# A change to a kernel

A Trainium2 kernel in raw Bass. Each change is traced through the code before it is run; then its result is given, and at the end why.

## The inputs

From the reference program:

~~~python
D_MODEL = 1024
BATCH = 1
SEQ = 256
DEPTH = 2
N_A = DEPTH // 2
N_B = DEPTH - N_A
CONV_W = 3
HEAD_DIM = 64
N_HEADS = D_MODEL // HEAD_DIM
N_KV_HEADS = 4
GROUP = N_HEADS // N_KV_HEADS
WINDOW = 128
BLOCK = 128
ROT_DIM = HEAD_DIM // 4
ROPE_THETA = 500000.0
D_FF = ((8 * D_MODEL // 3 + 255) // 256) * 256
EPS = 1e-6
NEG = -1e30
N_MIXERS = 2
DN_HEADS = 8
DN_HEAD_DIM = 128
DN_DIM = DN_HEADS * DN_HEAD_DIM
DN_CONV = 4
DN_CHUNK = 64
DN_IN = 4 * DN_DIM + 2 * DN_HEADS
MB_HEADS = 8
MB_HEAD_DIM = D_MODEL // MB_HEADS
MB_DIM = MB_HEADS * MB_HEAD_DIM
MB_BLOCK = 256
MB_TOPK = 3
MB_QCHUNK = 16
D_FF_2 = 4 * D_MODEL
RMS_EPS = 1e-6
N_DN_LAYERS = (DEPTH + 1) // 2
N_MB_LAYERS = DEPTH // 2
_drawn_inputs = setup_inputs
def setup_inputs(seed=0):
    out = dict(first_inputs(seed))
    for name, value in second_inputs(seed + 1).items():
        if name != "x":
            out[name + "_2"] = value
    return out
def setup_inputs(seed=0):
    import zlib
    import numpy as np
    out = dict(_drawn_inputs(seed))
    spreads = {}
    factors = {'b_sinks': 3.48,
     'mix_norm_g_2': 5.634,
     'mlp_norm_g_2': 11.23,
     'dn_out_norm_g_2': 8.0,
     'final_norm_g_2': 7.666}
    for name, (base, spread) in spreads.items():
        noise = np.random.default_rng([zlib.crc32(name.encode()), seed]).standard_normal(out[name].shape)
        drawn = base * np.exp(spread * noise) if base else spread * noise
        out[name] = __import__('jax').numpy.asarray(drawn.astype(out[name].dtype))
    for name, factor in factors.items():
        out[name] = (out[name] * factor).astype(out[name].dtype)
    return out
~~~

## The kernel

This version passes the check below. Parts that the changes do not touch are left out, as marked.

~~~python
from contextlib import ExitStack
import concourse.bass as bass
from concourse import mybir
ALU = mybir.AluOpType
ACT = mybir.ActivationFunctionType
F32 = mybir.dt.float32
F32R = mybir.dt.float32r
U8 = mybir.dt.uint8
X = mybir.AxisListType.X
P = 128
T = 256
NT = T // P
D = 1024
KC = D // P
FF = 2816
NF = FF // P
FF2 = 4096
NM = FF2 // P
# ... lines 19 to 24 left out
NHD = 8
SW_SCALE = HD ** -0.5
MB_SCALE = DH ** -0.5
RING = 6
RAW = 3
AHEAD = 4
BODY = RING
U_MIX = 0
U_MIXO = U_MIX + 3 * KC
U_FF = [U_MIXO + KC, 0]
U_KV = U_FF[0] + 3 * NF
U_Q = U_KV + 4
U_O = U_Q + KC
U_FF[1] = U_O + KC
U_DN = U_FF[1] + 3 * NF
U_DNO = U_DN + 4 * NHD
U_MLP = [U_DNO + KC, 0]
U_MB = U_MLP[0] + 2 * NM
U_MBV = U_MB + 2 * NHD
# ... lines 44 to 47 left out
G_A, G_F0, G_F1, G_KV, G_B, G_X0, G_X1, G_M0, G_M1 = [KC * n for n in range(9)]
G_CONV = 9 * KC
C_ID, C_INCL, C_STRICT, C_NEG, C_ONE = [P * n for n in range(5)]
# ... lines 51 to 56 left out
DN_STRAIGHT = 3 * BODY
W_SG, W_HX = 0, 3 * T
W_CSB, W_CU, W_Y = 6 * T, 8 * T, 10 * T
W_QTOK, W_QT, W_KDUP, W_KT, W_V, W_RT = 0, 2048, 4096, 5120, 6144, 6656
W_S, W_PT = 7168, 7168 + 3 * 768
W_MQK, W_MV = 0, 4096
W_QKV, W_Z, W_GRP = 0, 24 * T, 32 * T
# ... lines 64 to 72 stand in the diff
        CORE_BODY += [("pe", f"zT{_l - 1}"), ("dve", f"zT{_l - 1}_copy")]
    CORE_BODY += [("pe", f"d{_l}"), ("dve", f"x{_l}" if _l < LEVELS - 1 else "z_last")]
# ... lines 75 to 84 stand in the diff
    mine = [(s, k) for e, s, k in CORE_ORDER if e == engine]
    return mine.index((step, g)) + 1
def val(static, i, per):
    return static if i is None else i * per + static
def turns(eng, first, n, body, step):
    whole = n // body
    if whole > 1:
        with eng.Fori(0, whole) as i:
            for js in range(first, first + body):
                step(js, i)
        first, n = first + whole * body, n - whole * body
    for js in range(first, first + n):
        step(js, None)
def build(nc, a, out):
    ctx = ExitStack()
    with ctx:
        def sb(name, shape, dt=F32):
            return ctx.enter_context(nc.sbuf_tensor(name, shape, dt))
        def sem(name):
            return ctx.enter_context(nc.semaphore(name))
        w_raw = sb("w_raw", [P, RAW, 1024])
        w_hi = sb("w_hi", [P, RING, 1024], F32R)
        w_lo = sb("w_lo", [P, RING, 1024], F32R)
        h = sb("h", [P, NT, D])
        xh, xl = sb("xh", [P, KC, T], F32R), sb("xl", [P, KC, T], F32R)
        yh, yl = sb("yh", [P, KC, T], F32R), sb("yl", [P, KC, T], F32R)
# ... lines 111 to 117 stand in the diff
        lmask = sb("lmask", [P, 2 * LEVELS, P], U8)
        rows = work[0:96, W_CBUF:W_CBUF + 2 * P].rearrange("p (a n) -> p a n", a=2)
        wba = work[:, W_CBUF + 2 * P:W_CBUF + 3 * P].rearrange("p (k n) -> p k n", k=KC)
        gT = sb("gT", [P, 96])
        cT = sb("cT", [P, 96])
        og = sb("og", [P, 1])
        wba_split = sb("wba_split", [P, KC, 2, 16], F32R)
        sinks = sb("sinks", [P, NH])
        dtb, alog = sb("dtb", [P, NHD]), sb("alog", [P, NHD])
        sums = sb("sums", [P, 52])
        means = sb("means", [P, 52])
        rstd = sb("rstd", [P, 52])
# ... lines 130 to 139 left out
        qkss = sb("qkss", [P, 4, 16])
        pair = sb("pair", [P, 12, 16])
        oss = sb("oss", [P, 3, 16])
        acc = ctx.enter_context(nc.psum_tensor("acc", [P, 4, 512], F32))
        hp = ctx.enter_context(nc.psum_tensor("hp", [P, 4, 512], F32))
        ident = const[:, C_ID:C_ID + P]
        landed = [sem(f"landed{s}") for s in range(RAW)]
        hi_ready, lo_ready, unit_used = sem("hi_ready"), sem("lo_ready"), sem("unit_used")
        x_loaded, early_loaded, late_loaded, masks_loaded = (
            sem("x_loaded"), sem("early_loaded"), sem("late_loaded"), sem("masks_loaded"))
# ... lines 150 to 159 stand in the diff
            sem("c_copied"), sem("pad_zero"), sem("cu_step"), sem("y_ready"))
        act_done, hid_mul, hid_hi, hid_ready = (
            sem("act_done"), sem("hid_mul"), sem("hid_hi"), sem("hid_ready"))
        kv_copied, q_copied = sem("kv_copied"), sem("q_copied")
        rot_mul, rot_done, k_dup = sem("rot_mul"), sem("rot_done"), sem("k_dup")
        kT_ps, kT_copied, qT_ps, qT_copied = sem("kT_ps"), sem("kT_copied"), sem("qT_ps"), sem("qT_copied")
        sc_done, s_made, mx_done, nm_ready = sem("sc_done"), sem("s_made"), sem("mx_done"), sem("nm_ready")
        dsk_ready, p_ready, pt_ps, pt_ready = sem("dsk_ready"), sem("p_ready"), sem("pt_ps"), sem("pt_ready")
# ... lines 168 to 174 stand in the diff
            sem("conv_in"), sem("conv_first"), sem("conv_step"), sem("conv_silu"))
        z_ready, qk_sq, qk_ps = sem("z_ready"), sem("qk_sq"), sem("qk_ps")
        gc_ps = sem("gc_ps")
        core = {"pe": sem("core_tensor"), "act": sem("core_scalar"),
                "dve": sem("core_vector"), "pool": sem("core_pool")}
        def wk(at, n):
            return work[:, at:at + n]
        def small_psum(slot):
            return hp[:, slot, 0:T]
# ... lines 184 to 187 left out
        def core_buf(g, name):
# ... lines 189 to 194 left out
            at = W_GRP + ((g % 2) * 9 + where[name]) * 512
# ... lines 196 to 200 left out
        def out_psum(half, t):
            return (acc if half == 0 else hp)[:, t, :].rearrange("p (k n) -> p k n", k=4)
# ... lines 203 to 206 left out
        def per_pair(row, g):
            return pair[:, row, 4 * g:4 * g + 4].unsqueeze(2).broadcast_to([P, 4, P])
        def core_wait(eng, engine, step, g):
            eng.wait_ge(core[engine], core_value(engine, step, g))
        def wait_unit(eng, us, i=None):
# ... lines 212 to 220 stand in the diff
        @block.sync
        def _(sp_):
# ... lines 223 to 238 stand in the diff
                    .then_inc(late_loaded, 16)
                sp_.dma_start(sinks[:, :], a["b_sinks"].broadcast_to([P, NH])).then_inc(late_loaded, 16)
                sp_.dma_start(dtb[:, :], a["dn_dt_bias_2"].broadcast_to([P, NHD])).then_inc(late_loaded, 16)
                sp_.dma_start(alog[:, :], a["dn_a_log_2"].broadcast_to([P, NHD])).then_inc(late_loaded, 16)
            def load_gpost(p):
                vector = [a["a_post_norm"], a["ffn_post_norm"][0:1], a["b_post_norm"],
                          a["ffn_post_norm"][1:2], a["final_norm_g_2"].rearrange("(a d) -> a d", a=1)][p]
                if p >= 2:
                    sp_.wait_ge(h_new, 4 * (p - 2) + 4)
                sp_.dma_start(gpost[:, p % 2, :], vector.broadcast_to([P, D])).then_inc(gpost_loaded[p % 2], 16)
            def load(us, i, src, k):
                if us >= RAW or i is not None:
                    sp_.wait_ge(lo_ready, val(us - RAW + 1, i, BODY))
# ... lines 252 to 320 left out
            for t in range(NT):
                sp_.wait_ge(out_ready, t + 1)
                sp_.dma_start(out[0, t * P:(t + 1) * P, :], xn[:, t, :]).then_inc(stored, 16)
            sp_.wait_ge(stored, 16 * NT)
        @block.gpsimd
        def _(pool):
# ... lines 327 to 329 left out
            def pre(n, t):
# ... lines 331 to 337 left out
            def post(m, t):
                e = 2 * m + t
                c = 36 + 2 * e
                pool.wait_ge(post_sq, 2 * e + 2)
                nc.gpsimd.tensor_scalar(means[:, c:c + 1], sums[:, c:c + 1], sums[:, c + 1:c + 2], EPS,
                                        ALU.add, ALU.add).then_inc(post_mean, 1)
                pool.wait_ge(post_mean, e + 1)
                nc.gpsimd.tensor_tensor(rstd[:, c:c + 1], means[:, c:c + 1], half_neg[:, 0:1], ALU.pow) \
                    .then_inc(post_rstd, 1)
# ... lines 347 to 359 left out
            for e, step, g in CORE_ORDER:
# ... lines 361 to 365 left out
                    ins = nc.gpsimd.tensor_tensor(core_buf(g, "gs"), each(const[:, C_STRICT:C_STRICT + P]),
                                                  per_pair(3, g), ALU.mult)
                elif step == "decmask":
                    core_wait(pool, "act", "dec", g)
# ... lines 370 to 386 left out
        def _(act):
            def split(us, i=None):
                if us >= N_UNITS:
                    return
                act.wait_ge(landed[us % RAW], val(16 * (us // RAW + 1), i, 16 * BODY // RAW))
                if us >= RING or i is not None:
                    act.wait_ge(unit_used, val(us - RING + 1, i, BODY))
                nc.scalar.activation(w_hi[:, us % RING, :], w_raw[:, us % RAW, :], ACT.Copy).then_inc(hi_ready, 1)
            def splits(u0, n):
                for u in range(u0, u0 + n):
                    split(u + AHEAD)
            def pre_square(n, t):
                for half in range(2):
                    c = 4 * n + 2 * t + half
                    if n == 0:
                        act.wait_ge(x_loaded, 16)
                    else:
                        wait_h(act, n, t, half)
# ... lines 405 to 421 stand in the diff
                act.wait_ge(xf_ready, n_hi[0])
                nc.scalar.activation(hi[:, 4 * half:4 * half + 4, t * P:(t + 1) * P],
                                     xf[:, n_hi[0] % 2, :].rearrange("p (k n) -> p k n", k=4), ACT.Copy) \
                    .then_inc(xhi_ready, 1)
            def norm(n, post, his=None):
                his = his or [xh]
                if post:
                    for t in range(NT):
# ... lines 430 to 448 stand in the diff
                split(us + AHEAD, i)
                split(us + AHEAD + 1, i)
                wait_unit(act, us, i)
                if js >= 2 or i is not None:
                    act.wait_ge(y_ready, val(js - 1, i, 2))
                nc.scalar.activation(wk(W_CSB + (js % 2) * T, T), mix_psum(js, 0), ACT.Copy).then_inc(c_copied, 1)
                split(us + AHEAD + 2, i)
# ... lines 456 to 480 left out
            def relu2(layer):
                u0, cb = U_MLP[layer], 2 * NF + NM * layer
                def relu(js, i, unit):
                    wait_unit(act, unit, i)
                    act.wait_ge(hid_mul, val(cb + js - 2, i, 3))
# ... lines 486 to 500 left out
            def heads(first, n, scale, sink):
# ... lines 502 to 514 left out
                def pt_copy(k):
# ... lines 516 to 519 left out
                    nc.scalar.activation(pt_buf(i), hp[:, 0:2, 0:384], ACT.Copy).then_inc(pt_ready, 1)
# ... lines 521 to 525 left out
                for m in range(4):
                    half, t = m // 2, m % 2
                    act.wait_ge(oT_ps, (0 if sink else 4) + m + 1)
                    nc.scalar.activation(xh[:, 4 * half:4 * half + 4, t * P:(t + 1) * P], out_psum(half, t), ACT.Copy) \
                        .then_inc(oT_hi, 1)
            swiglu(0)
            norm(2, True, [xh, yh])
            splits(U_KV, 4)
            for t in range(NT):
                wait_unit(act, U_Q - 1)
                nc.scalar.activation(wk(W_KDUP + t * 512, 512).rearrange("p (g c n) -> p g c n", g=4, c=2)[:, :, 0, :],
                                     acc[:, 2 + t, 0:256].rearrange("p (g n) -> p g n", g=4), ACT.Copy)
                nc.scalar.activation(wk(W_V + t * 256, 256), acc[:, 2 + t, 256:512], ACT.Copy).then_inc(kv_copied, 1)
# ... lines 539 to 545 stand in the diff
                                     ACT.Copy).then_inc(q_copied, 1)
            for t in range(NT):
                act.wait_ge(kT_ps, t + 1)
                nc.scalar.activation(wk(W_KT, 1024).rearrange("p (g n) -> p g n", g=4)[:, :, t * P:(t + 1) * P],
                                     hp[:, 2 + t, :].rearrange("p (g n) -> p g n", g=4), ACT.Copy).then_inc(kT_copied, 1)
            for t in range(NT):
                for half in range(2):
                    act.wait_ge(qT_ps, 2 * t + half + 1)
                    nc.scalar.activation(
                        wk(W_QT + half * 1024, 1024).rearrange("p (g n) -> p g n", g=4)[:, :, t * P:(t + 1) * P],
                        hp[:, 2 * t + half, :].rearrange("p (g n) -> p g n", g=4), ACT.Copy).then_inc(qT_copied, 1)
# ... lines 557 to 569 left out
            def conv(js, i):
# ... lines 571 to 577 left out
                nc.scalar.activation(wk(c + 3, T), small_psum(js % 3), ACT.Copy).then_inc(conv_in, 1)
# ... lines 579 to 583 left out
            def silu(js, i):
                act.wait_ge(conv_step, val(3 * (js + 1), i, 3 * BODY))
                at = val(W_QKV + js * T, i, BODY * T)
# ... lines 587 to 593 left out
            for js in range(DN_STRAIGHT, 24):
                conv(js, None)
                if js - DN_STRAIGHT < 4:
                    part = js - DN_STRAIGHT
# ... lines 598 to 610 left out
            for e, step, g in CORE_ORDER:
# ... lines 612 to 615 left out
                if step == "dec":
                    core_wait(act, "pe", "decay", g)
                    if g >= 2:
                        core_wait(act, "pe", "oT", g - 2)
                    ins = nc.scalar.activation(buf("decI"), bank(2), ACT.Exp)
                elif step == "knT_copy":
                    core_wait(act, "pe", "knT", g)
                    if g >= 2:
                        core_wait(act, "dve", "yl", g - 2)
# ... lines 625 to 628 left out
                elif step == "x_copy":
                    core_wait(act, "pe", "xT", g)
                    core_wait(act, "dve", "kd", g)
# ... lines 632 to 654 left out
            def qk_copy(js, i):
                split(U_MB + js + AHEAD, i)
                wait_unit(act, U_MB + js, i)
                nc.scalar.activation(work[:, bass.ds(val(W_MQK + js * T, i, BODY * T), T)], small_psum(js % 3),
                                     ACT.Copy).then_inc(mb_copied, 1)
            turns(act, 0, 16, BODY, qk_copy)
# ... lines 661 to 667 stand in the diff
                                     ACT.Copy).then_inc(mbv_copied, 1)
            heads(NH // 2, NHD // 2, MB_SCALE, False)
            splits(U_MBO, KC)
            norm(7, False)
            relu2(1)
# ... lines 673 to 675 left out
        def _(dve):
            def split(us, i=None):
                if us >= N_UNITS:
                    return
                dve.wait_ge(hi_ready, val(us + 1, i, BODY))
                nc.vector.tensor_tensor(w_lo[:, us % RING, :], w_raw[:, us % RAW, :],
                                        w_hi[:, us % RING, :].bitcast(F32), ALU.subtract).then_inc(lo_ready, 1)
# ... lines 683 to 686 left out
            def pre(n, gains):
                for gain, hi, lo in gains:
                    for t in range(NT):
                        for half in range(2):
                            n_f = n_hi[0] + half + 1
                            dve.wait_ge(xT_ps, 4 * n + 2 * t + half + 1)
                            if n_f > 2:
                                dve.wait_ge(xT_ready, n_f - 2)
                            nc.vector.tensor_tensor(
# ... lines 696 to 698 left out
                                ALU.mult).then_inc(xf_ready, 1)
                        for half in range(2):
                            n_hi[0] += 1
                            at = (slice(None), slice(4 * half, 4 * half + 4), slice(t * P, (t + 1) * P))
                            dve.wait_ge(xhi_ready, n_hi[0])
                            nc.vector.tensor_tensor(
                                lo[at], xf[:, n_hi[0] % 2, :].rearrange("p (k n) -> p k n", k=4),
                                hi[at].bitcast(F32), ALU.subtract).then_inc(xT_ready, 1)
            def post(m):
                dve.wait_ge(gpost_loaded[m % 2], 16 * (m // 2 + 1))
                for t in range(NT):
                    e = 2 * m + t
                    for half in range(2):
                        cols = slice(512 * half, 512 * half + 512)
                        dve.wait_ge(post_sq, 2 * e + half + 1)
                        nc.vector.tensor_tensor(xn[:, t, cols], acc[:, 2 * t + half, :], gpost[:, m % 2, cols],
                                                ALU.mult).then_inc(post_tmp, 1)
                    dve.wait_ge(post_tmp, 2 * e + 2)
                    dve.wait_ge(post_rstd, e + 1)
                    for half in range(2):
                        at = (slice(None), t, slice(512 * half, 512 * half + 512))
                        nc.vector.scalar_tensor_tensor(out=h[at], in0=xn[at], scalar=rstd[:, 36 + 2 * e:37 + 2 * e],
# ... lines 721 to 728 stand in the diff
            nc.vector.tensor_copy(gT[:, :], acc[:, 0, 0:96])
            nc.vector.tensor_copy(cT[:, :], acc[:, 1, 0:96]).then_inc(gains_ready, 1)
# ... lines 731 to 738 stand in the diff
                for n in range(3):
                    split(us + AHEAD + n, i)
                cu = wk(W_CU, T + 2)
                y = wk(W_Y + (js % 2) * T, T)
                def tap(w):
                    return gT[:, bass.ds(val(G_CONV + w * KC + js, i, 2), 1)]
# ... lines 745 to 766 left out
            def hidden(js, i, cb, ring, up_bank, unit):
# ... lines 768 to 771 left out
                nc.vector.tensor_tensor(hx, hp[:, up_bank, 0:T], sg, ALU.mult).then_inc(hid_mul, 1)
# ... lines 773 to 777 left out
            def swiglu(layer):
                u0, cb = U_FF[layer], NF * layer
# ... lines 780 to 792 left out
            def relu2(layer):
                u0, cb = U_MLP[layer], 2 * NF + NM * layer
# ... lines 795 to 821 left out
            def heads(first, n, sink):
                def scores(k):
# ... lines 824 to 829 left out
                    ps = acc[:, 2 * (i % 2):2 * (i % 2) + 2, 0:384]
# ... lines 831 to 878 left out
            def out_T(hi, lo, s):
                for n in range(4):
                    half, t = n // 2, n % 2
                    at = (slice(None), slice(4 * half, 4 * half + 4), slice(t * P, (t + 1) * P))
# ... lines 883 to 897 left out
            for t in range(NT):
                dve.wait_ge(kv_copied, t + 1)
                kd = wk(W_KDUP + t * 512, 512).rearrange("p (g c n) -> p g c n", g=4, c=2)
                rotary(t, kd[:, :, 0, :], t, NKV)
                dve.wait_ge(rot_done, 2 * (t + 1))
                nc.vector.tensor_copy(kd[:, :, 1, :], kd[:, :, 0, :]).then_inc(k_dup, 1)
# ... lines 904 to 939 left out
            th = lambda v: v.rearrange("p (h t) -> p h t", t=2)
# ... lines 941 to 982 left out
            for e, step, g in CORE_ORDER:
# ... lines 984 to 987 left out
                if step == "kscale":
                    core_wait(dve, "pe", "kvT", g)
# ... lines 990 to 993 left out
                elif step == "kd":
                    core_wait(dve, "dve", "kscale", g)
                    ins = nc.vector.tensor_tensor(buf("kd"), buf("kn"), per_pair(5, g), ALU.mult)
                elif step == "attn":
                    core_wait(dve, "pe", "scores", g)
                    core_wait(dve, "pool", "decmask", g)
                    ins = nc.vector.tensor_tensor(buf("attnT"), bank(2), buf("decI"), ALU.mult)
                elif step == "b":
                    ins = nc.vector.tensor_tensor(buf("B"), bank(3), buf("decS"), ALU.mult)
                elif step == "z0":
                    core_wait(dve, "act", "z_init", g)
                    core_wait(dve, "dve", "b", g)
                    ins = nc.vector.copy_predicated(buf("Z"), level(0, 1), buf("B"))
                elif step[0] == "x":
                    n = int(step[1:])
                    core_wait(dve, "pe", f"d{n}", g)
# ... lines 1010 to 1042 left out
                elif step == "y":
                    core_wait(dve, "pe", "oT", g)
# ... lines 1045 to 1051 left out
                else:
                    core_wait(dve, "dve", "yh", g)
# ... lines 1054 to 1079 left out
        def _(pe):
            mm = nc.tensor.matmul
            def take(us, i=None):
                pe.wait_ge(lo_ready, val(us + 1, i, BODY))
            def feature_chunk(us, i, ps, hi, lo):
                take(us, i)
                wh = w_hi[:, us % RING, :].rearrange("p (k n) -> p k n", k=KC)
                wl = w_lo[:, us % RING, :].rearrange("p (k n) -> p k n", k=KC)
                for k in range(KC):
                    mm(ps, wh[:, k, :], hi[:, k, :], start=(k == 0), stop=False)
                    mm(ps, wh[:, k, :], lo[:, k, :], start=False, stop=False)
# ... lines 1091 to 1129 stand in the diff
            def pre(n, sets=1):
# ... lines 1131 to 1159 stand in the diff
            pe.wait_ge(gains_ready, 1)
            pre(0)
            def mixer(js, i):
                us = U_MIX + 3 * js
                if js >= 2 or i is not None:
# ... lines 1165 to 1167 left out
                for kind in range(2 if js == 0 and i is None else 0, 3):
                    feature_chunk(us + kind, i, mix_psum(js, kind), xh, xl)
            for js in range(2):
                mixer(js, None)
            turns(pe, 2, KC - 2, 2, mixer)
            project_out(U_MIXO, yh, yl, y_ready, lambda k: max(k + 1, KC - 1))
            pre(1)
            def down(us, i, js, cb, ring, first=False):
                pe.wait_ge(hid_ready, val(cb + js + 1, i, ring))
# ... lines 1177 to 1183 stand in the diff
                    for n in range(2):
                        feature_chunk(us + n, i, hp[:, 2 * (js % 2) + n, 0:T], xh, xl)
                def step(js, i):
                    us = u0 + 2 + 3 * js
                    gate_up(us, i, js + 1)
                    down(us + 2, i, js, cb, 2, first=(js == 0))
                first_pair(u0, [hp[:, n, 0:T] for n in range(2)])
# ... lines 1191 to 1194 left out
            def relu2(layer):
                u0, cb = U_MLP[layer], 2 * NF + NM * layer
# ... lines 1197 to 1206 left out
            def heads(first, n, sink):
# ... lines 1208 to 1214 left out
                def scores(k):
# ... lines 1216 to 1218 left out
                    if not sink and k < NT:
                        pe.wait_ge(mbv_copied, k + 1)
                    for hd in range(2):
                        q, key = qk(2 * k + hd)
                        ps = acc[:, 2 * (i % 2) + hd, :]
# ... lines 1224 to 1258 left out
                for k in range(n + 3):
# ... lines 1260 to 1267 left out
                    if k == n + 1:
                        pe.wait_ge(s_made, first + n)
                        turn_out(0, first + n // 2)
                u0, base = (U_O, 0) if sink else (U_MBO, 4)
                for k in range(KC - 3):
                    pe.wait_ge(oT_ready, base + (2 if k < 4 else 4))
# ... lines 1274 to 1280 stand in the diff
                us = U_KV + n
                take(us)
                pe.wait_ge(xT_ready, pre.ready - 5 + n // 2)
                for kk in range(2):
                    k, cols = 2 * n + kk, slice(512 * kk, 512 * kk + 512)
                    for t in range(NT):
                        rows_ = slice(t * P, (t + 1) * P)
                        mm(acc[:, 2 + t, :], xh[:, k, rows_], w_hi[:, us % RING, cols], start=(k == 0), stop=False)
                        mm(acc[:, 2 + t, :], xh[:, k, rows_], w_lo[:, us % RING, cols], start=False, stop=False)
                        ins = mm(acc[:, 2 + t, :], xl[:, k, rows_], w_hi[:, us % RING, cols], start=False, stop=(k == KC - 1))
                ins.then_inc(unit_used, 1)
            take(U_Q)
            pe.wait_ge(xT_ready, pre.ready - 1)
            row_tile(U_Q, 0, yh[:, 0, :], yl[:, 0, :], True, False)
            pe.wait_ge(kv_copied, NT)
            row_tile(U_Q, 1, yh[:, 0, :], yl[:, 0, :], True, False).then_inc(unit_used, 1)
# ... lines 1297 to 1303 stand in the diff
                    at = W_KDUP + t * 512 + g * P
                    ins = nc.tensor.transpose(hp[:, 2 + t, g * P:(g + 1) * P], wk(at, P), ident)
                ins.then_inc(kT_ps, 1)
            for t in range(NT):
                pe.wait_ge(rot_done, 2 * (2 + t + 1))
                if t == 1:
                    pe.wait_ge(kT_copied, NT)
                for half in range(2):
                    for k in range(4):
                        at = W_QTOK + t * D + (4 * half + k) * P
# ... lines 1314 to 1320 left out
            def gate_inputs(t):
                pe.wait_ge(wba_step, 2)
                pe.wait_ge(xT_ready, pre.ready)
                ps = acc[:, 0, 32 * t:32 * t + 32]
# ... lines 1325 to 1335 left out
            def row_sums(part):
                pe.wait_ge(qk_sq, part + 1)
# ... lines 1338 to 1363 left out
            for e, step, g in CORE_ORDER:
# ... lines 1365 to 1378 left out
                elif step == "decay":
                    core_wait(pe, "pool", "gs", g)
# ... lines 1381 to 1384 left out
                    for p in pairs:
                        ins = mm(bank(2)[:, p, :], buf("gs")[:, p, :], const[:, C_INCL:C_INCL + P], start=True, stop=True)
                elif step == "knT":
                    core_wait(pe, "dve", "kscale", g)
                    for p in pairs:
                        nc.tensor.transpose(bank(0)[:, p, :], buf("kn")[:, p, :], ident)
                    for p in pairs:
# ... lines 1392 to 1397 stand in the diff
                        mm(bank(2)[:, p, :], buf("knT")[:, p, :], qT(p), start=True, stop=True)
                        ins = mm(bank(3)[:, p, :], buf("knT")[:, p, :], buf("kbT")[:, p, :], start=True, stop=True)
                elif step == "xT":
                    core_wait(pe, "dve", "z0", g)
                    for p in pairs:
                        ins = nc.tensor.transpose(bank(0)[:, p, :], buf("Z")[:, p, :], ident)
                elif step[0] == "y":
                    n = int(step[1:])
                    if n == 1:
                        core_wait(pe, "act", "x_copy", g)
# ... lines 1408 to 1452 left out
                else:
                    if g == 2:
                        core_wait(pe, "dve", "yl", 1)
                        for k in range(4):
                            take(U_DNO + k)
                            row_tile(U_DNO + k, 0, yh[:, k, :], yl[:, k, :], k == 0, False)
                    core_wait(pe, "dve", "on", g)
                    for p in pairs:
                        ins = nc.tensor.transpose(bank(3)[:, p, :], buf("o")[:, p, :], ident)
                ins.then_inc(core["pe"], 1)
            core_wait(pe, "dve", "yl", 2)
            for k in range(4):
# ... lines 1465 to 1471 stand in the diff
            def mb_chunk(js, i):
                if js >= 3 or i is not None:
                    pe.wait_ge(mb_copied, val(js - 2, i, BODY))
                feature_chunk(U_MB + js, i, small_psum(js % 3), xh, xl)
            first_pair(U_MB, [small_psum(0), small_psum(1)])
            mb_chunk(2, None)
# ... lines 1478 to 1484 stand in the diff
            relu2(1)
_INS = ["x", "a_pre_norm", "a_w_in", "a_conv_w", "a_w_out", "a_post_norm", "ffn_pre_norm", "ffn_w_gate_up",
        "ffn_w_down", "ffn_post_norm", "kv_norm", "w_kv", "b_pre_norm", "b_w_q", "b_sinks", "b_w_o", "b_post_norm",
        "mix_norm_g_2", "mlp_norm_g_2", "dn_w_in_2", "dn_conv_w_2", "dn_a_log_2", "dn_dt_bias_2",
        "dn_out_norm_g_2", "dn_w_out_2", "mb_w_in_2", "mb_w_out_2", "mlp_w_up_2", "mlp_w_down_2", "final_norm_g_2"]
# ... lines 1490 to 1531 left out
~~~

## The check

Each version is built for the chip and then run in the instruction-level simulator with its race detector on. The run must end, and the outputs must be finite and agree with the reference within bounds. A version can fail by a data race, a semaphore race, a deadlock, NaN or inf, wrong values, a read of memory that it has not written, or a refusal by the build. The simulator fills memory that was never written with NaN and refuses most reads of bytes that still belong to an earlier tile.

## Change 1, to the kernel above

~~~diff
--- before.py
+++ after.py
@@ -64,9 +64,9 @@
 W_SQ, W_CBUF, W_YBUF = W_GRP, W_GRP + 16 * T, W_GRP + 16 * T + 3 * 260
 N_WORK = W_GRP + 2 * 9 * 512
 W_JUNK = N_WORK - 4 * D
-CORE_HEAD = [("pool", "gs"), ("pe", "kvT"), ("pe", "decay"), ("dve", "kscale"), ("dve", "kd")]
-CORE_BODY = [("act", "dec"), ("pool", "decmask"), ("pe", "knT"), ("act", "knT_copy"), ("act", "z_init"),
-             ("pe", "scores"), ("dve", "attn"), ("dve", "b"), ("dve", "z0"), ("pe", "xT"), ("act", "x_copy")]
+CORE_HEAD = [("pool", "gs"), ("pe", "kvT"), ("pe", "decay"), ("dve", "kscale"), ("pe", "knT")]
+CORE_BODY = [("dve", "kd"), ("act", "dec"), ("pool", "decmask"), ("act", "knT_copy"), ("act", "z_init"),
+             ("pe", "scores"), ("dve", "b"), ("dve", "z0"), ("dve", "attn"), ("pe", "xT"), ("act", "x_copy")]
 for _l in range(1, LEVELS):
     CORE_BODY += [("pe", f"y{_l}"), ("act", f"y{_l}_copy")]
     if 1 < _l:
@@ -75,10 +75,12 @@
 CORE_BODY += [("pe", "vn0"), ("act", "vn0_copy"), ("pe", "state"), ("act", "state_copy"), ("pe", "o0"),
               ("pe", "kqs"), ("dve", "rhs1"), ("dve", "t1"), ("pe", "vn1"), ("act", "vn1_copy"), ("pe", "o1")]
 CORE_OUT = [("dve", "o"), ("act", "osq"), ("pool", "omean"), ("pool", "orstd")]
-CORE_TAIL = [("dve", "on"), ("pe", "oT"), ("dve", "y"), ("dve", "yh"), ("dve", "yl")]
+CORE_NORM = [("dve", "on"), ("pe", "oT")]
+CORE_TAIL = [("dve", "y"), ("dve", "yh"), ("dve", "yl")]
 CORE_ORDER = [(e, s, g) for steps, groups in (
     (CORE_HEAD, (0, 1)), (CORE_BODY, (0, 1)), (CORE_HEAD[:1], (2, 3)), (CORE_OUT, (0, 1)),
-    (CORE_HEAD[1:], (2, 3)), (CORE_TAIL, (0, 1)), (CORE_BODY, (2, 3)), (CORE_OUT, (2, 3)), (CORE_TAIL, (2, 3)))
+    (CORE_HEAD[1:], (2, 3)), (CORE_NORM + CORE_TAIL, (0, 1)), (CORE_BODY, (2, 3)), (CORE_OUT, (2, 3)),
+    (CORE_NORM, (2, 3)), (CORE_TAIL, (2,)), (CORE_TAIL, (3,)))
               for e, s in steps for g in groups]
 BA_IN, BA_G, BA_SUMS = 4, 8, 9
 def core_value(engine, step, g):
@@ -111,7 +113,6 @@
         xn = sb("xn", [P, NT, D])
         xf = sb("xf", [P, 2, 512])
         gpost = sb("gpost", [P, 2, D])
-        diag = sb("diag", [P, NT, P])
         hh, hl = sb("hh", [P, 3, T], F32R), sb("hl", [P, 3, T], F32R)
         work = sb("work", [P, N_WORK])
         const = sb("const", [P, N_CONST])
@@ -150,10 +151,10 @@
         gpost_loaded = [sem(f"gpost_loaded{s}") for s in range(2)]
         rows_T, gains_ready, pool_const = sem("rows_T"), sem("gains_ready"), sem("pool_const")
         pre_sq, pre_mean, pre_rstd = sem("pre_sq"), sem("pre_mean"), sem("pre_rstd")
-        diag_ready, xT_ps, xf_ready, xhi_ready, xT_ready = (
-            sem("diag_ready"), sem("xT_ps"), sem("xf_ready"), sem("xhi_ready"), sem("xT_ready"))
-        acc_first, post_sq, post_mean, post_rstd = (
-            sem("acc_first"), sem("post_sq"), sem("post_mean"), sem("post_rstd"))
+        xn_ready, xT_ps, xf_ready, xhi_ready, xT_ready = (
+            sem("xn_ready"), sem("xT_ps"), sem("xf_ready"), sem("xhi_ready"), sem("xT_ready"))
+        acc_part, post_sq, post_mean, post_rstd = (
+            sem("acc_part"), sem("post_sq"), sem("post_mean"), sem("post_rstd"))
         post_tmp, h_new, out_ready, stored = (
             sem("post_tmp"), sem("h_new"), sem("out_ready"), sem("stored"))
         c_copied, pad_zero, cu_step, y_ready = (
@@ -168,7 +169,7 @@
         pv_done, den_ready, rinv_ready, o_made = (
             sem("pv_done"), sem("den_ready"), sem("rinv_ready"), sem("o_made"))
         oT_ps, oT_hi, oT_ready = sem("oT_ps"), sem("oT_hi"), sem("oT_ready")
-        mb_copied, mbv_copied, qv_first = sem("mb_copied"), sem("mbv_copied"), sem("qv_first")
+        mb_copied, mbv_copied, qv_part = sem("mb_copied"), sem("mbv_copied"), sem("qv_part")
         wba_step, ba_ps, ba_step, ba_act, ba_pool = (
             sem("wba_step"), sem("ba_ps"), sem("ba_step"), sem("ba_act"), sem("ba_pool"))
         conv_in, conv_first, conv_step, conv_silu = (
@@ -212,9 +213,10 @@
             eng.wait_ge(unit_used, val(us + 1, i, BODY))
         def wait_h(eng, n, t, half):
             eng.wait_ge(h_new, 4 * (n - 1) + 2 * t + half + 1)
-        def wait_acc(eng, m, t):
-            if t == 0:
-                eng.wait_ge(acc_first, m + 1)
+        def wait_acc(eng, m, t, half):
+            q = 2 * t + half
+            if q < 3:
+                eng.wait_ge(acc_part, 3 * m + q + 1)
             else:
                 wait_unit(eng, LAST_UNIT[m])
         block = ctx.enter_context(nc.Block())
@@ -223,16 +225,6 @@
             x_t = a["x"].rearrange("b (t p) d -> p (b t) d", p=P)
             sp_.dma_start(h[:, :, :], x_t).then_inc(x_loaded, 16)
             sp_.dma_start(const[:, :], a["consts"]).then_inc(early_loaded, 16)
-            def rows_in(at, k, vector):
-                sp_.dma_start(rows[at:at + k, 0, :], vector).then_inc(early_loaded, 16)
-            for at, name, l in ((G_A, "a_pre_norm", 0), (G_F0, "ffn_pre_norm", 0), (G_F1, "ffn_pre_norm", 1),
-                                (G_B, "b_pre_norm", 0), (G_X0, "mix_norm_g_2", 0), (G_X1, "mix_norm_g_2", 1),
-                                (G_M0, "mlp_norm_g_2", 0), (G_M1, "mlp_norm_g_2", 1)):
-                rows_in(at, KC, a[name][l].rearrange("(k p) -> k p", p=P))
-            rows_in(G_KV, KC, a["kv_norm"].rearrange("(k p) -> k p", p=P))
-            rows_in(G_CONV, 3 * KC, a["a_conv_w"].rearrange("a w (k p) -> (a w k) p", p=P))
-            sp_.dma_start(rows[:, 1, :], a["dn_conv_w_2"].rearrange("a w (k p) -> (a w k) p", p=P)) \
-                .then_inc(early_loaded, 16)
             def late_loads():
                 sp_.dma_start(og[:, :], a["dn_out_norm_g_2"].rearrange("a d -> d a")).then_inc(late_loaded, 16)
                 sp_.dma_start(wba, a["dn_w_in_2"][0].rearrange("(k p) n -> p k n", p=P)[:, :, 4 * D:4 * D + 16]) \
@@ -405,17 +397,17 @@
                     nc.scalar.activation(wk(W_JUNK + 1024 * t + 512 * half, 512), h[:, t, 512 * half:512 * half + 512],
                                          ACT.Square, scale=D ** -0.5, accum_out=sums[:, c:c + 1]).then_inc(pre_sq, 1)
             def post_square(m, t):
-                wait_acc(act, m, t)
                 for half in range(2):
+                    wait_acc(act, m, t, half)
                     c = 36 + 4 * m + 2 * t + half
                     nc.scalar.activation(wk(W_JUNK + (2 + t) * D + 512 * half, 512), acc[:, 2 * t + half, :],
                                          ACT.Square, scale=D ** -0.5, accum_out=sums[:, c:c + 1]).then_inc(post_sq, 1)
-            def pre_diag(n, t):
-                if n == 0:
-                    act.wait_ge(early_loaded, 16 * 12)
+            def pre_scale(n, t):
                 act.wait_ge(pre_rstd, 2 * n + t + 1)
-                nc.scalar.activation(diag[:, t, :], ident, ACT.Copy, scale=rstd[:, 4 * n + 2 * t:4 * n + 2 * t + 1]) \
-                    .then_inc(diag_ready, 1)
+                for half in range(2):
+                    cols = slice(512 * half, 512 * half + 512)
+                    nc.scalar.activation(xn[:, t, cols], h[:, t, cols], ACT.Copy,
+                                         scale=rstd[:, 4 * n + 2 * t:4 * n + 2 * t + 1]).then_inc(xn_ready, 1)
             n_hi = [0]
             def pre_hi(hi, t, half):
                 n_hi[0] += 1
@@ -430,19 +422,33 @@
                         post_square(n - 1, t)
                 pre_square(n, 0)
                 if n:
-                    pre_diag(n, 0)
+                    pre_scale(n, 0)
                 pre_square(n, 1)
                 if not n:
-                    pre_diag(n, 0)
+                    pre_scale(n, 0)
+                    pre_scale(n, 1)
+                    split(0)
+                    split(1)
                 pre_hi(his[0], 0, 0)
-                pre_diag(n, 1)
+                if n:
+                    pre_scale(n, 1)
                 for r, hi in enumerate(his):
                     for t in range(NT):
                         for half in range(2):
                             if r or t or half:
                                 pre_hi(hi, t, half)
+            def rows_in(at, k, vector):
+                act.dma_start(rows[at:at + k, 0, :], vector).then_inc(early_loaded, 16)
+            for at, name, l in ((G_A, "a_pre_norm", 0), (G_F0, "ffn_pre_norm", 0), (G_F1, "ffn_pre_norm", 1),
+                                (G_B, "b_pre_norm", 0), (G_X0, "mix_norm_g_2", 0), (G_X1, "mix_norm_g_2", 1),
+                                (G_M0, "mlp_norm_g_2", 0), (G_M1, "mlp_norm_g_2", 1)):
+                rows_in(at, KC, a[name][l].rearrange("(k p) -> k p", p=P))
+            rows_in(G_KV, KC, a["kv_norm"].rearrange("(k p) -> k p", p=P))
+            rows_in(G_CONV, 3 * KC, a["a_conv_w"].rearrange("a w (k p) -> (a w k) p", p=P))
+            act.dma_start(rows[:, 1, :], a["dn_conv_w_2"].rearrange("a w (k p) -> (a w k) p", p=P)) \
+                .then_inc(early_loaded, 16)
             norm(0, False)
-            for u in range(AHEAD):
+            for u in range(2, AHEAD):
                 split(u)
             def mixer(js, i):
                 us = U_MIX + 3 * js
@@ -539,7 +545,7 @@
             splits(U_Q, KC)
             for t in range(NT):
                 if t == 0:
-                    act.wait_ge(qv_first, 1)
+                    act.wait_ge(qv_part, 2)
                 else:
                     wait_unit(act, U_O - 1)
                 nc.scalar.activation(wk(W_QTOK + t * D, D).rearrange("p (a n) -> p a n", a=2), acc[:, 2 * t:2 * t + 2, :],
@@ -661,7 +667,7 @@
             splits(U_MBV, KC)
             for t in range(NT):
                 if t == 0:
-                    act.wait_ge(qv_first, 2)
+                    act.wait_ge(qv_part, 3 + 2)
                 else:
                     wait_unit(act, U_MBO - 1)
                 nc.scalar.activation(wk(W_MV + t * D, D).rearrange("p (a n) -> p a n", a=2), acc[:, 2 * t:2 * t + 2, :],
@@ -721,8 +727,8 @@
                                                        in1=h[at], op0=ALU.mult, op1=ALU.add).then_inc(h_new, 1)
             def residual(m):
                 for t in range(NT):
-                    wait_acc(dve, m, t)
                     for half in range(2):
+                        wait_acc(dve, m, t, half)
                         at = (slice(None), t, slice(512 * half, 512 * half + 512))
                         nc.vector.tensor_tensor(h[at], acc[:, 2 * t + half, :], h[at], ALU.add).then_inc(h_new, 1)
             dve.wait_ge(rows_T, 1)
@@ -731,8 +737,10 @@
             dve.wait_ge(gains_ready, 1)
             nc.vector.memset(wk(W_CU, 2), 0.0).then_inc(pad_zero, 1)
             dve.wait_ge(pad_zero, 1)
+            split(0)
+            split(1)
             pre(0, [(G_A, xh, xl)])
-            for u in range(AHEAD):
+            for u in range(2, AHEAD):
                 split(u)
             def mixer(js, i):
                 us = U_MIX + 3 * js
@@ -1091,39 +1099,41 @@
                     ins = mm(ps, wl[:, k, :], hi[:, k, :], start=False, stop=(k == KC - 1))
                 ins.then_inc(unit_used, 1)
                 return ins
+            def row_bank(us, t, half, hi, lo, first, last):
+                cols = slice(512 * half, 512 * half + 512)
+                wh, wl = w_hi[:, us % RING, cols], w_lo[:, us % RING, cols]
+                th, tl = hi[:, t * P:(t + 1) * P], lo[:, t * P:(t + 1) * P]
+                ps = acc[:, 2 * t + half, :]
+                mm(ps, th, wh, start=first, stop=False)
+                mm(ps, th, wl, start=False, stop=False)
+                return mm(ps, tl, wh, start=False, stop=last)
             def row_tile(us, t, hi, lo, first, last):
-                wh, wl = w_hi[:, us % RING, :], w_lo[:, us % RING, :]
-                th, tl = hi[:, t * P:(t + 1) * P], lo[:, t * P:(t + 1) * P]
-                for half in range(2):
-                    cols = slice(512 * half, 512 * half + 512)
-                    ps = acc[:, 2 * t + half, :]
-                    mm(ps, th, wh[:, cols], start=first, stop=False)
-                    mm(ps, th, wl[:, cols], start=False, stop=False)
-                    ins = mm(ps, tl, wh[:, cols], start=False, stop=last)
-                return ins
+                row_bank(us, t, 0, hi, lo, first, last)
+                return row_bank(us, t, 1, hi, lo, first, last)
             def row_unit(us, i, hi, lo, first, last):
                 take(us, i)
                 for t in range(NT):
                     ins = row_tile(us, t, hi, lo, first, last)
                 ins.then_inc(unit_used, 1)
-            def finish(us, operands, waits, first_done):
-                for t in range(NT):
+            def finish(us, operands, waits, part_done):
+                for q in range(4):
+                    t, half = q // 2, q % 2
                     for n, (hi, lo) in enumerate(operands):
-                        if t == 0:
+                        if q == 0:
                             take(us + n)
                             if waits:
                                 pe.wait_ge(hid_ready, waits[n])
-                        ins = row_tile(us + n, t, hi, lo, False, n == len(operands) - 1)
-                        if t == 1:
+                        ins = row_bank(us + n, t, half, hi, lo, False, n == len(operands) - 1)
+                        if q == 3:
                             ins.then_inc(unit_used, 1)
-                    if t == 0:
-                        ins.then_inc(first_done, 1)
+                    if q < 3:
+                        ins.then_inc(part_done, 1)
             def project_out(u0, hi, lo, sem_, value):
                 for k in range(KC - 3):
                     pe.wait_ge(sem_, value(k))
                     row_unit(u0 + k, None, hi[:, k, :], lo[:, k, :], k == 0, False)
                 pe.wait_ge(sem_, value(KC - 1))
-                finish(u0 + KC - 3, [(hi[:, k, :], lo[:, k, :]) for k in range(KC - 3, KC)], None, acc_first)
+                finish(u0 + KC - 3, [(hi[:, k, :], lo[:, k, :]) for k in range(KC - 3, KC)], None, acc_part)
             def stay_busy(n):
                 for _ in range(n):
                     mm(hp[:, 3, :], ident, const[:, 0:512], start=True, stop=True)
@@ -1131,29 +1141,31 @@
                 if n:
                     stay_busy(3)
                 for t in range(NT):
-                    pe.wait_ge(diag_ready, 2 * n + t + 1)
                     for half in range(2):
+                        pe.wait_ge(xn_ready, 4 * n + 2 * t + half + 1)
                         for k in range(4):
                             c = (4 * half + k) * P
-                            ins = mm(hp[:, 2 * t + half, k * P:(k + 1) * P], h[:, t, c:c + P], diag[:, t, :],
-                                     start=True, stop=True)
+                            ins = nc.tensor.transpose(hp[:, 2 * t + half, k * P:(k + 1) * P], xn[:, t, c:c + P], ident)
                         ins.then_inc(xT_ps, 1)
                 pre.ready += 4 * sets
             pre.ready = 0
             def first_pair(us, banks):
                 for half in range(2):
-                    pe.wait_ge(xT_ready, pre.ready - 1 + half)
-                    for n, ps in enumerate(banks):
-                        if half == 0:
-                            take(us + n)
-                        wh = w_hi[:, (us + n) % RING, :].rearrange("p (k n) -> p k n", k=KC)
-                        wl = w_lo[:, (us + n) % RING, :].rearrange("p (k n) -> p k n", k=KC)
-                        for k in range(4 * half, 4 * half + 4):
-                            mm(ps, wh[:, k, :], xh[:, k, :], start=(k == 0), stop=False)
-                            mm(ps, wh[:, k, :], xl[:, k, :], start=False, stop=False)
-                            ins = mm(ps, wl[:, k, :], xh[:, k, :], start=False, stop=(k == KC - 1))
-                        if half == 1:
-                            ins.then_inc(unit_used, 1)
+                    for part in range(2):
+                        pe.wait_ge((xhi_ready, xT_ready)[part], pre.ready - 1 + half)
+                        for n, ps in enumerate(banks):
+                            if half == 0 and part == 0:
+                                take(us + n)
+                            wh = w_hi[:, (us + n) % RING, :].rearrange("p (k n) -> p k n", k=KC)
+                            wl = w_lo[:, (us + n) % RING, :].rearrange("p (k n) -> p k n", k=KC)
+                            for k in range(4 * half, 4 * half + 4):
+                                if part == 0:
+                                    mm(ps, wh[:, k, :], xh[:, k, :], start=(k == 0), stop=False)
+                                    mm(ps, wl[:, k, :], xh[:, k, :], start=False, stop=False)
+                                else:
+                                    ins = mm(ps, wh[:, k, :], xl[:, k, :], start=False, stop=(k == KC - 1))
+                            if half == 1 and part == 1:
+                                ins.then_inc(unit_used, 1)
             pe.wait_ge(early_loaded, 16 * 12)
             nc.tensor.transpose(acc[:, 0, 0:96], rows[:, 0, :], const[0:96, C_ID:C_ID + 96])
             nc.tensor.transpose(acc[:, 1, 0:96], rows[:, 1, :], const[0:96, C_ID:C_ID + 96]).then_inc(rows_T, 1)
@@ -1177,7 +1189,7 @@
                 row_unit(us, i, hh[:, js % ring, :], hl[:, js % ring, :], first, False)
             def last_downs(us, js, cb, ring):
                 finish(us, [(hh[:, (js + n) % ring, :], hl[:, (js + n) % ring, :]) for n in range(2)],
-                       [cb + js + 1, cb + js + 2], acc_first)
+                       [cb + js + 1, cb + js + 2], acc_part)
             def swiglu(layer):
                 u0, cb = U_FF[layer], NF * layer
                 def gate_up(us, i, js):
@@ -1274,7 +1286,7 @@
                     row_unit(u0 + k, None, xh[:, k, :], xl[:, k, :], k == 0, False)
                     if k == 0:
                         turn_out(1, first + n)
-                finish(u0 + KC - 3, [(xh[:, k, :], xl[:, k, :]) for k in range(KC - 3, KC)], None, acc_first)
+                finish(u0 + KC - 3, [(xh[:, k, :], xl[:, k, :]) for k in range(KC - 3, KC)], None, acc_part)
             swiglu(0)
             pre(2, 2)
             for n in range(4):
@@ -1297,7 +1309,7 @@
             for k in range(1, KC - 3):
                 pe.wait_ge(xT_ready, pre.ready - 1 + k // 4)
                 row_unit(U_Q + k, None, yh[:, k, :], yl[:, k, :], False, False)
-            finish(U_Q + KC - 3, [(yh[:, k, :], yl[:, k, :]) for k in range(KC - 3, KC)], None, qv_first)
+            finish(U_Q + KC - 3, [(yh[:, k, :], yl[:, k, :]) for k in range(KC - 3, KC)], None, qv_part)
             for t in range(NT):
                 pe.wait_ge(k_dup, t + 2)
                 for g in range(NKV):
@@ -1392,6 +1404,7 @@
                         ins = nc.tensor.transpose(bank(1)[:, p, :], buf("kb")[:, p, :], ident)
                 elif step == "scores":
                     core_wait(pe, "act", "knT_copy", g)
+                    core_wait(pe, "act", "dec", g)
                     if g >= 2:
                         core_wait(pe, "dve", "y", g - 2)
                     for p in pairs:
@@ -1465,7 +1478,7 @@
                 row_tile(U_DNO + k, 1, yh[:, k, :], yl[:, k, :], k == 0, False).then_inc(unit_used, 1)
             row_unit(U_DNO + 4, None, yh[:, 4, :], yl[:, 4, :], False, False)
             core_wait(pe, "dve", "yl", 3)
-            finish(U_DNO + 5, [(yh[:, k, :], yl[:, k, :]) for k in range(5, KC)], None, acc_first)
+            finish(U_DNO + 5, [(yh[:, k, :], yl[:, k, :]) for k in range(5, KC)], None, acc_part)
             pre(5)
             relu2(0)
             pre(6)
@@ -1478,7 +1491,7 @@
             turns(pe, 3, 2 * NHD - 3, BODY, mb_chunk)
             for k in range(KC - 3):
                 row_unit(U_MBV + k, None, xh[:, k, :], xl[:, k, :], k == 0, False)
-            finish(U_MBV + KC - 3, [(xh[:, k, :], xl[:, k, :]) for k in range(KC - 3, KC)], None, qv_first)
+            finish(U_MBV + KC - 3, [(xh[:, k, :], xl[:, k, :]) for k in range(KC - 3, KC)], None, qv_part)
             pe.wait_ge(mb_copied, 2 * NHD)
             heads(NH // 2, NHD // 2, False)
             pre(7)
~~~

### Trace

**Step 1. The diff, hunk by hunk.**
- Core order: `knT` moves into `CORE_HEAD` and `kd` into `CORE_BODY`. On DVE, `b` and `z0` now come before `attn`. The tail is split into `CORE_NORM` and `CORE_TAIL`.
- `diag` is removed and `xn` takes its role. `diag_ready` becomes `xn_ready`, `acc_first` becomes `acc_part`, and `qv_first` becomes `qv_part`.
- `wait_acc` now takes a half and counts three increments per m.
- The small row loads move from the sync queue to the scalar queue. They still increment `early_loaded`.
- `post_square` and `residual` wait per bank, and `pre_diag` becomes `pre_scale`.
- Splits 0 and 1 move ahead, on both ACT and DVE.
- The Q and MB V copies wait for 2 and 5.
- PE gains `row_bank`, a bank-wise `finish`, transposes in `pre`, and a two-part `first_pair`.
- `scores` gains a wait on `dec`.

**Step 2. Row loads.** Do the counts still add up? `const` gives 1, the eight named vectors 8, `kv_norm` 1, `a_conv_w` 1 and `dn_conv_w_2` 1. That is 12, and PE waits `early_loaded, 16 * 12`, the full total, so no partial count is trusted. The Trainium skill's DMA page says DMAs issued from SP and ACT use the same engines and that only the full count means landed. The rows sit at work columns 12288 to 12543. `W_JUNK` is 17408 - 4096 = 13312, so `pre_square` does not touch them. ACT loses its own `early_loaded` wait, but `pre_scale` no longer reads `ident`.

**Step 3. `xn` as the scaled input.** At n = 0, `pre_square` waits `x_loaded`, and `pre_scale` follows `pre_rstd` 1 and 2. ACT gives `xn_ready` 1 to 4, and PE waits `4 * n + 2 * t + half + 1`, also 1 to 4. At n = 1 both sides use 5 to 8.

Can ACT overwrite `xn` while DVE's `post` reads it? The multiply that reads `xn[at]` increments `h_new`. `pre_square` waits for that value, and `pre_rstd` needs both halves of t. The next DVE write of `xn` waits `post_sq`, which follows `wait_acc` and so PE's later matmuls. The transposes are fp32 into fp32 `hp`, a legal output. This hazard is closed for the printed users. Uses of `xn` in omitted lines cannot be examined.

**Step 4. Early splits.** ACT runs `split(0)`, `split(1)`, then `pre_hi`. DVE waits `hi_ready` 1 and 2 before `pre`. `landed[0]` and `landed[1]` need no prior release. The later loops start at 2, so the increments stay in order and nothing waits in a cycle.

**Step 5. `finish` and its readers.** With three operands, q = 0 accumulates all three into bank 0 and gives `acc_part` 1. Banks 1 and 2 give 2 and 3, and q = 3 increments `unit_used` once per operand. A reader at m = 0 waits 1, 2, 3, then `LAST_UNIT[0]`. At m = 4 it waits 13, 14, 15. ACT reads bank q while PE writes bank q + 1, so the banks differ. DVE `post` reads bank q only after ACT's `post_sq`. For Q, `qv_part` 2 means banks 0 and 1 are complete. For MB V, 3 + 2 = 5 means the same. The counts hold.

**Step 6. `first_pair`.** Part 0 waits `xhi_ready` at `pre.ready - 1`, which is 3 for the first set, and reads only `xh`. Blocks (0, half 0) and (1, half 0) are then written. Could the matmuls overwrite `hp` that DVE still reads? The third hi block follows the third `xf`, and DVE is past banks 0 and 1 by then. Only bank 3 may still be in use. The printed calls for swiglu and MB write `hp` banks 0 and 1. The `xl` reads wait for `xT_ready`. Calls in omitted lines remain unseen.

**Step 7. `knT` and `kd` moved.** `knT` waits `core_wait(pe, "dve", "kscale", g)`, which supplies its `kn` and `kb`, and it does not use `kd`. `kd` still waits for `kscale`, and `x_copy` still waits for `kd`. The slot map of `core_buf` is omitted, so aliasing cannot be settled in full. The printed data dependencies hold.

**Step 8. `b` ahead of `attn`.** The old DVE body for groups 0 and 1 ran `attn`(0), `attn`(1), `b`(0), `b`(1). The waits were all in `attn`:
`core_wait(dve, "pe", "scores", g)` and `core_wait(dve, "pool", "decmask", g)`.
The branch for `b` is only
`ins = nc.vector.tensor_tensor(buf("B"), bank(3), buf("decS"), ALU.mult)`.
It has no wait, and the diff leaves it alone.

The new DVE sequence is `kscale`(0), `kscale`(1), `kd`(0), `kd`(1), `b`(0), `b`(1), `z0`(0), `z0`(1), `attn`(0), `attn`(1). What orders `b`(0) after PE's `scores`(0), which writes `bank(3)`? `kd`(0) and `kd`(1) wait for `kscale`, which waits for PE `kvT`, an earlier PE step. PE still has `decay`, `knT` and `scores` ahead. `scores` must also wait for ACT's `knT_copy`. Nothing printed covers it.

**Step 9. Possible cover for `b`.** Could a later wait help? `z0` waits `z_init` and `b`, but it follows `b`. `attn` has both needed waits and now runs after it. `decS` has the same gap: no DVE wait on `decmask` stands before `b`. The new `core_wait(pe, "act", "dec", g)` in `scores` orders PE behind ACT and does nothing for DVE. Four lines at the head of DVE's core loop are omitted. The explicit waits in `attn`, `x` and `kscale` suggest no general wait stands there.

The second trip is the same. `b`(2) follows `kd`(2) and `kd`(3), and neither reaches `scores`(2). `b`(3) is later only by `b`(2).

**Step 10. The tail split.** For groups 2 and 3 the order becomes `on`, `oT`, then y, yh, yl of 2, then those of 3. PE waits for `yl` 2 and then `yl` 3 by computed positions in `CORE_ORDER`, so those counts follow the new list.

**Step 11. Weighing.** The fault that every schedule meets is `b`(0): its read of `bank(3)` is unordered with PE's write in `scores`(0), and its read of `decS` is unordered with Pool's `decmask`(0). The PSUM skill page adds that a TensorE write and a VectorE read of one bank and quadrant at once collide. Stale values or NaN could follow through `B` and `Z`, but the race detector should meet the unordered pair first. The forecast is a data race, with omitted lines at the loop head as the only reservation.

Verdict before the run: it fails with a data race (chance of passing: 5 in 100).

### Result

The version failed with a data race.

~~~text
RaceCondition: Single-core race (core 0)
READ(work) without proper synchronization with prior op WRITE(work) which is Pool instruction #48, but this READ is only synchronized with Pool instructions through #45.
Prior Instruction I-781 :  PL TensorTensor wait:S[core_scalar]>=1 out=[dt.float32@work_set+11264:[[17408, 128], [1, 512]]] in=[dt.float32@xn_set+512:[[2048, 128], [1, 512]], dt.float32@const_set+384:[[1316, 128], [0, 4], [1, 128]]] op=AluOpType.mult 
Current Instruction I-3605 : DVE TensorTensor out=[dt.float32@work_set+12288:[[17408, 128], [1, 512]]] in=[dt.float32@acc_set+1536:[[2048, 128], [1, 512]], dt.float32@work_set+11264:[[17408, 128], [1, 512]]] op=AluOpType.mult  update:S[core_vector]++1
~~~

## Trying a fix

Steps 8 and 9 found this fault. DVE I-3605 is `b`(0), reading `bank(3)` at `acc_set+1536` and `decS` at `work_set+11264`. Pool I-781, instruction #48, wrote `decS` in `decmask`(0), but DVE is synchronized only through #45. `b` needs both waits of `attn`.

~~~diff
--- before.py
+++ after.py
@@ -1008,4 +1008,6 @@
                     ins = nc.vector.tensor_tensor(buf("attnT"), bank(2), buf("decI"), ALU.mult)
                 elif step == "b":
+                    core_wait(dve, "pe", "scores", g)
+                    core_wait(dve, "pool", "decmask", g)
                     ins = nc.vector.tensor_tensor(buf("B"), bank(3), buf("decS"), ALU.mult)
                 elif step == "z0":
~~~

Both producers of each `b` are now waited for, in all four groups, and `scores` and `decmask` need nothing from `b` or `attn` of their group, so no cycle appears. No count changes. The remaining risk is `attn` behind `z0`: a left-out PE step that overwrites `bank(2)` may have relied on `z0` to cover `attn`. The printed `xT` writes only `bank(0)`, so a pass is more likely than not. Chance of passing: 77 in 100.

The patched version passed the check.

The pass confirms that the two waits in `b` close the race; it was not shown on a chip. They cure the fault. The same two waits in `attn` now repeat what `b` of that group has already waited for, so they could be dropped. That version was not run. The pass also shows that the forecast's doubt about a left-out PE step on `bank(2)` met no race here. The forecast that no cycle appears rested in part on left-out lines of `decmask` and `knT_copy`; the pass shows that they closed none. Nothing of the change is given up.

## Why change 1 failed

A read needs a wait that reaches the write it depends on, when another engine made that write. The rule comes from the message and from the Trainium skill's overview: engines run in parallel and only semaphores order them. Before the change, `attn`(0) and `attn`(1) ran ahead of `b` on DVE and carried its waits. A chip would be exposed too: `decS` could be stale, and a PE write meeting a VectorE read in one bank and quadrant can raise a collision.

The trace in hindsight. Steps 8 and 9 decided it: the bare `b` branch, the moved `attn`, and the missing `decmask` wait. The 3 in step 6 is right for the set of `pre(0)`, after which `pre.ready` is 4; the printed `first_pair` call in `swiglu(0)` follows `pre(1)`, when `pre.ready` is 8, so its first wait is for 7. Step 11 put the `bank(3)` pair beside `decS`; the message names only the read of `work`. Steps 3, 6, 7 and 9 leaned on omitted lines. The result settles the doubt of step 9: nothing at the loop head covers `decmask`. The pass of the patched version supports the closings of steps 2 to 7 in the simulator.

To carry over. When a step list is reordered, look for each step, with or without waits of its own, that relied on the waits of an earlier step on the same engine, and check everything that it reads or overwrites against the new order.
